# A change to a kernel

A Trainium2 kernel in Tile. Each change is traced through the code before it is run; then its result is given, and at the end why.

## The inputs

From the reference program:

~~~python
D_MODEL = 2048
BATCH = 1
SEQ = 256
DEPTH = 1
DEC_BATCH = 8
DEC_SEQ = 8
PAST_LEN = 2048
PAGE_SIZE = 128
META_TOKENS = 16
D_INNER = 2 * D_MODEL
SSD_HEAD_DIM = 64
SSD_HEADS = D_INNER // SSD_HEAD_DIM
SSD_STATE = 128
SSD_GROUPS = 8
SSD_CONV_W = 4
SSD_CHUNK = 128
SSD_CONV_DIM = D_INNER + 2 * SSD_GROUPS * SSD_STATE
SC_WIDTH = D_MODEL
SC_CONV_W = 3
PROJ_COLS = D_INNER + SSD_CONV_DIM + SSD_HEADS + 4 * SC_WIDTH + 2 * D_MODEL
EPS = 1e-6
kernel_name = "hybrid_ssd_shortconv_gated_decode_step"
_drawn_inputs = setup_inputs
def setup_inputs(seed: int = 0) -> dict:
    key = jax.random.key(seed)
    ks = jax.random.split(key, 24)
    f32 = jnp.float32
    nrm = lambda k, shp, s: jax.random.normal(k, shp, f32) * s
    dt0 = jnp.exp(jax.random.uniform(ks[10], (DEPTH, SSD_HEADS), f32,
                                     np.log(1e-3).astype(np.float32), np.log(1e-1).astype(np.float32)))
    dt_bias = dt0 + jnp.log(-jnp.expm1(-dt0))
    return {
        "x_prompt": nrm(ks[0], (BATCH, SEQ, D_MODEL), 1.0),
        "x_sample": nrm(ks[1], (DEC_BATCH, DEC_SEQ, D_MODEL), 1.0),
        "state_ssd_conv": nrm(ks[2], (DEPTH, DEC_BATCH, SSD_CONV_W - 1, SSD_CONV_DIM), 1.0),
        "state_ssm": nrm(ks[3], (DEPTH, DEC_BATCH, SSD_HEADS, SSD_HEAD_DIM, SSD_STATE), 0.5),
        "state_sconv": nrm(ks[4], (DEPTH, DEC_BATCH, SC_CONV_W - 1, SC_WIDTH), 1.0),
        "meta_tokens": nrm(ks[5], (META_TOKENS, D_MODEL), 1.0),
        "norm_w": 1.0 + nrm(ks[6], (DEPTH, D_MODEL), 0.02),
        "w_in": nrm(ks[7], (DEPTH, D_MODEL, PROJ_COLS), D_MODEL ** -0.5),
        "ssd_conv_w": nrm(ks[8], (DEPTH, SSD_CONV_W, SSD_CONV_DIM), SSD_CONV_W ** -0.5),
        "ssd_conv_b": nrm(ks[9], (DEPTH, SSD_CONV_DIM), 0.02),
        "dt_bias": dt_bias,
        "a_log": jnp.log(jax.random.uniform(ks[11], (DEPTH, SSD_HEADS), f32, 1.0, 16.0)),
        "d_skip": 1.0 + nrm(ks[12], (DEPTH, SSD_HEADS), 0.1),
        "ssd_norm_w": 1.0 + nrm(ks[13], (DEPTH, D_INNER), 0.02),
        "w_ssd_out": nrm(ks[14], (DEPTH, D_INNER, D_MODEL), D_INNER ** -0.5),
        "sconv_w": nrm(ks[15], (DEPTH, SC_CONV_W, SC_WIDTH), SC_CONV_W ** -0.5),
        "w_sconv_out": nrm(ks[16], (DEPTH, SC_WIDTH, D_MODEL), SC_WIDTH ** -0.5),
        "w_o": nrm(ks[17], (DEPTH, D_MODEL, D_MODEL), D_MODEL ** -0.5),
        "final_norm_w": 1.0 + nrm(ks[18], (D_MODEL,), 0.02),
    }
def setup_inputs(seed=0):
    import zlib
    import numpy as np
    out = dict(_drawn_inputs(seed))
    spreads = {}
    factors = {}
    for name, (base, spread) in spreads.items():
        noise = np.random.default_rng([zlib.crc32(name.encode()), seed]).standard_normal(out[name].shape)
        drawn = base * np.exp(spread * noise) if base else spread * noise
        out[name] = __import__('jax').numpy.asarray(drawn.astype(out[name].dtype))
    for name, factor in factors.items():
        out[name] = (out[name] * factor).astype(out[name].dtype)
    return out
~~~

## The kernel

This version passes the check below.

~~~python
from contextlib import ExitStack
import concourse.bass as bass
import concourse.tile as tile
from concourse import mybir
from concourse._compat import with_exitstack
F32 = mybir.dt.float32
F32R = mybir.dt.float32r
AF = mybir.ActivationFunctionType
ALU = mybir.AluOpType
PSUM = bass.MemoryType.PSUM
P = 128
T = 336
META = 16
TV = T - META
DM = 2048
KT = DM // P
NB = 8
NG = 8
NH = 64
HP = 64
EPS = 1e-6
NSTEP = 22
C_ID, C_U, C_M1, C_UQ, C_M1Q, C_ONE = 0, 128, 256, 384, 464, 544
C_SE, C_SY, C_SEG = 672, 800, 880
C_ALL = 888
V_CW, V_CB, V_NW, V_SNW, V_SCW, V_FW, V_D = 0, 192, 240, 256, 288, 336, 352
V_ALL = 384
def fb(ap):
    return ap.bitcast(F32)
def bc(ap, shape):
    return ap.to_broadcast(shape)
@with_exitstack
def tile_hybrid_step(ctx, tc, xT, w1, w2, wdt, wso, wsc, wo, cmask, vec, hvec, convst, sconvst, h0T,
                     yT, convo, ssmp, ssms, sconvo):
    nc = tc.nc
    mult, add, sub = ALU.mult, ALU.add, ALU.subtract
    keep = ctx.enter_context(tc.tile_pool(name="keep", bufs=1))
    wp = ctx.enter_context(tc.tile_pool(name="wp", bufs=3))
    ps = ctx.enter_context(tc.tile_pool(name="ps", bufs=2, space=PSUM))
    dr = ctx.enter_context(tc.tile_pool(name="dr", bufs=1, space=bass.MemoryType.DRAM))
    ac_d = [dr.tile([NH, n], F32, name=f"ac_d{c}") for c, n in enumerate((P, P, 80))]
    mb_d = dr.tile([KT, P, TV], F32, name="mb_d")
    sg_d = dr.tile([KT, P, TV], F32, name="sg_d")
    xq_d = [dr.tile([80, 4, 512], F32, name=f"xq_d{i}") for i in range(2)]
    bq_d = [dr.tile([80, 4, P], F32, name=f"bq_d{i}") for i in range(2)]
    V = keep.tile([P, V_ALL], F32, name="V")
    CR = keep.tile([P, C_ALL], F32R, name="CR")
    HV = keep.tile([NH, 2], F32, name="HV")
    SCS = keep.tile([P, KT, 9, 2], F32, name="SCS")
    ya = keep.tile([P, KT, T], F32, name="ya")
    hhi = keep.tile([P, KT, T], F32R, name="hhi")
    hlo = keep.tile([P, KT, T], F32R, name="hlo")
    CM = fb(CR)
    ident = CM[:, C_ID:C_ID + P]
    ones = CM[:, C_ONE:C_ONE + P]
    m1R, m1qR, onesR = CR[:, C_M1:C_M1 + P], CR[:80, C_M1Q:C_M1Q + 80], CR[:, C_ONE:C_ONE + P]
    uR, uqR = CR[:, C_U:C_U + P], CR[:80, C_UQ:C_UQ + 80]
    U, UQ = CM[:, C_U:C_U + P], CM[:80, C_UQ:C_UQ + 80]
    mhalf = keep.tile([P, 1], F32, name="mhalf")
    nc.vector.memset(mhalf, -0.5)
    def col(base, i):
        return V[:, base + i:base + i + 1]
    def wblk(src, n=1024):
        raw = wp.tile([P, 1024], F32, name="wraw")
        nc.sync.dma_start(raw[:, :n], src)
        hi = wp.tile([P, 1024], F32R, name="whi")
        nc.scalar.activation(hi[:, :n], raw[:, :n], AF.Copy)
        lo = wp.tile([P, 1024], F32R, name="wlo")
        nc.vector.tensor_tensor(lo[:, :n], raw[:, :n], fb(hi[:, :n]), sub)
        return hi, lo
    def mm(out, hi, lo, xh, xl, base, nk, k0, first, last, m=P):
        for k in range(nk):
            w = hi[:, base + k * m:base + k * m + m]
            nc.tensor.matmul(out, w, xh(k0 + k), start=first and k == 0, stop=False)
            nc.tensor.matmul(out, w, xl(k0 + k), start=False, stop=False)
        for k in range(nk):
            w = lo[:, base + k * m:base + k * m + m]
            nc.tensor.matmul(out, w, xh(k0 + k), start=False, stop=last and k == nk - 1)
    def unit(src, xh, xl, n):
        pt = ps.tile([P, 512], F32, name="pj")
        for half in range(2):
            hi, lo = wblk(src[:, half * 1024:half * 1024 + 1024])
            mm(pt[:, :n], hi, lo, xh, xl, 0, 8, half * 8, half == 0, half == 1)
        return pt[:, :n]
    def proj(src, t0):
        return unit(src, lambda k: hhi[:, k, t0:T], lambda k: hlo[:, k, t0:T], T - t0)
    def rstd(pool, sums, t0, inv, eps):
        nt, w = T - t0, T // 3
        spans = [(a, a + w) for a in (0, w, nt - w)]
        pt_ = ps.tile([P, 512], F32, name="ms")
        for c, (a, b) in enumerate(spans):
            for i, sq in enumerate(sums):
                nc.tensor.matmul(pt_[:w, c:c + 1], sq[:, a:b], ones[:, 0:1],
                                 start=i == 0, stop=i == len(sums) - 1)
        m = pool.tile([P, 3], F32, name="rs_m", bufs=1)
        r = pool.tile([P, 3], F32, name="rs_r", bufs=1)
        nc.vector.tensor_scalar(m[:w], pt_[:w, 0:3], inv, eps, mult, add)
        nc.gpsimd.tensor_tensor(r[:w], m[:w], bc(mhalf[:w], [w, 3]), ALU.pow)
        yield
        pb_ = ps.tile([P, 512], F32, name="ms")
        for c, (a, b) in enumerate(spans):
            dg = pool.tile([P, P], F32, name="rs_d", tag="cbm", bufs=2)
            nc.vector.tensor_scalar(dg[:w, :w], ident[:w, :w], r[:w, c:c + 1], None, mult)
            nc.tensor.matmul(pb_[:, a:b], ones[:w, :], dg[:w, :w], start=True, stop=True)
        yield
        return pb_[:, :nt]
    def eights(ap, w=8):
        return ap.rearrange("p (b t) -> p b t", t=w)
    def run(gen):
        while True:
            try:
                next(gen)
            except StopIteration as e:
                return e.value
    act = keep.tile([P, 3, NH], F32, name="act")
    dtt = keep.tile([P, 3, NH], F32, name="dtt")
    tet = keep.tile([P, 3, NH], F32, name="tet")
    eat = keep.tile([P, 3, NH], F32, name="eat")
    eaY = keep.tile([P, NH], F32, name="eaY")
    cdec = keep.tile([P, 2, NH], F32, name="cdec")
    decS = keep.tile([P, NB, NH], F32, name="decS")
    CH = ((0, P), (P, P), (2 * P, 80))
    with tc.tile_pool(name="pa", bufs=2) as pa:
        nc.sync.dma_start(V, vec)
        nc.sync.dma_start(ya[:, 0:2, :], xT[:, 0:2, :])
        wb = [[wblk(w2[16][:, 0:1024])], []]
        nc.sync.dma_start(ya[:, 2:4, :], xT[:, 2:4, :])
        nc.sync.dma_start(ya[:, 4:8, :], xT[:, 4:8, :])
        wb[1].append(wblk(w2[32][:, 0:1024]))
        nc.sync.dma_start(ya[:, 8:12, :], xT[:, 8:12, :])
        wb[0].append(wblk(w2[16][:, 1024:2048]))
        nc.sync.dma_start(ya[:, 12:16, :], xT[:, 12:16, :])
        wb[1].append(wblk(w2[32][:, 1024:2048]))
        nc.gpsimd.tensor_scalar(V[:, V_CW:V_CW + 240], V[:, V_CW:V_CW + 240], 0.5, None, mult)
        nc.gpsimd.tensor_scalar(V[:, V_SCW:V_SCW + 48], V[:, V_SCW:V_SCW + 48], 0.5, None, mult)
        uhi = pa.tile([P, KT, T], F32R, name="uhi", tag="vhi", bufs=1)
        ulo = pa.tile([P, KT, T], F32R, name="ulo", tag="vlo", bufs=1)
        for k in range(KT):
            nc.scalar.activation(uhi[:, k, :], ya[:, k, :], AF.Copy, scale=col(V_NW, k))
            nc.vector.scalar_tensor_tensor(ulo[:, k, :], ya[:, k, :], col(V_NW, k), fb(uhi[:, k, :]), mult, sub)
        pu = [ps.tile([P, 512], F32, name="pj") for _ in range(2)]
        for half in range(2):
            for k in range(8):
                for i in range(2):
                    hi, lo = wb[i][half]
                    kk = 8 * half + k
                    for j, (w, x) in enumerate(((hi, uhi), (hi, ulo), (lo, uhi))):
                        nc.tensor.matmul(pu[i][:, :T - 14], w[:, k * P:k * P + P], x[:, kk, 14:],
                                         start=kk == 0 and j == 0, stop=kk == 15 and j == 2)
        def uproj(src, t0):
            return unit(src, lambda k: uhi[:, k, t0:T], lambda k: ulo[:, k, t0:T], T - t0)
        def conv_in(j, pr, pre=None, fac=None):
            c_s = pa.tile([P, T - 14], F32, name="c_s")
            if fac is None:
                nc.scalar.activation(c_s, pre[0] if pre else pr(w2[16 + j], 14), AF.Copy)
            else:
                nc.vector.tensor_tensor(c_s, pr(w2[16 + j], 14), fac, mult)
            ph = pre[1] if pre else pr(w2[32 + j], 14)
            up = pa.tile([P, 338], F32, name="up")
            ups = eights(up[:, 258:338], 10)
            nc.vector.tensor_tensor(up[:, :258], c_s[:, :258], ph[:, :258], mult)
            nc.vector.tensor_tensor(ups[:, :, 2:10], eights(c_s[:, 258:]), eights(ph[:, 258:]), mult)
            return up, ups
        def conv_out(j, up, ups, z, b):
            nc.gpsimd.tensor_copy(ups[:, :, 0:2], SCS[:, j, 1:9, :])
            nc.gpsimd.tensor_copy(SCS[:, j, 0, :], up[:, 256:258])
            nc.gpsimd.tensor_copy(SCS[:, j, 1:9, :], ups[:, :, 8:10])
            uc = pa.tile([P, 336], F32, name="uc")
            nc.vector.tensor_scalar(uc, up[:, 0:336], col(V_SCW, 3 * j), None, mult)
            nc.vector.scalar_tensor_tensor(uc, up[:, 1:337], col(V_SCW, 3 * j + 1), uc, mult, add)
            nc.vector.scalar_tensor_tensor(uc, up[:, 2:338], col(V_SCW, 3 * j + 2), uc, mult, add)
            z = z()
            th = pa.tile([P, TV], F32, name="thz")
            nc.scalar.activation(th, z, AF.Tanh, scale=0.5)
            nc.vector.scalar_tensor_tensor(th, th, 1.0, z, add, mult)
            nc.vector.tensor_tensor(th, th, b(), mult)
            nc.vector.tensor_tensor(th[:, :256], th[:, :256], uc[:, :256], mult)
            nc.vector.tensor_tensor(eights(th[:, 256:]), eights(th[:, 256:]), eights(uc[:, 256:336], 10)[:, :, 2:10],
                                    mult)
            return th
        up0, ups0 = conv_in(0, None, [p[:, :T - 14] for p in pu])
        sacc = pa.tile([P, T], F32, name="sacc", bufs=1)
        for k in range(KT):
            sq = pa.tile([P, T], F32, name="sq") if k else sacc
            nc.scalar.activation(sq, ya[:, k, :], AF.Square)
            if k:
                nc.vector.tensor_tensor(sacc, sacc, sq, add)
        def consts(a, b):
            craw = wp.tile([P, 1024], F32, name="craw", tag="wraw")
            nc.sync.dma_start(craw[:, :b - a], cmask[:, a:b])
            nc.vector.tensor_copy(CR[:, a:b], craw[:, :b - a])
        consts(0, C_SE)
        rs = run(rstd(pa, [sacc], 0, 1.0 / DM, EPS))
        rsb = pa.tile([P, T], F32, name="rsb", bufs=1)
        nc.scalar.activation(rsb, rs, AF.Copy)
        rs2 = pa.tile([P, T], F32, name="rs2", bufs=1)
        nc.vector.tensor_tensor(rs2, rsb, rs, mult)
        def scaled(w, name, **kw):
            f = pa.tile([P, TV], F32, name=name, **kw)
            nc.vector.tensor_tensor(f, uproj(w, META), rsb[:, META:], mult)
            return f
        zf = [scaled(w2[48], "zf", bufs=1)]
        bf = [scaled(w2[0], "bf", bufs=1)]
        u1 = conv_in(1, uproj, fac=rs2[:, 14:])
        zf.append(scaled(w2[49], "zf1", tag="sq"))
        bf.append(scaled(w2[1], "bf1", tag="sq"))
        nc.sync.dma_start(SCS, sconvst)
        for k in range(KT):
            hf = ya[:, k, :]
            nc.vector.scalar_tensor_tensor(hf, hf, col(V_NW, k), rsb, mult, mult)
            nc.scalar.activation(hhi[:, k, :], hf, AF.Copy)
            nc.vector.tensor_tensor(hlo[:, k, :], hf, fb(hhi[:, k, :]), sub)
        nc.vector.tensor_tensor(up0[:, :258], up0[:, :258], rs2[:, 14:272], mult)
        nc.vector.tensor_tensor(ups0[:, :, 2:10], ups0[:, :, 2:10], eights(rs2[:, 272:]), mult)
        vhi = pa.tile([P, KT, TV], F32R, name="vhi", bufs=1)
        vlo = pa.tile([P, KT, TV], F32R, name="vlo", bufs=1)
        for j in range(KT):
            u = (up0, ups0) if j == 0 else u1 if j == 1 else conv_in(j, proj)
            if j == 3:
                nc.sync.dma_start(HV, hvec)
                consts(C_SE, C_ALL)
            th = conv_out(j, *u, lambda: zf[j] if j < len(zf) else proj(w2[48 + j], META),
                          lambda: bf[j] if j < len(bf) else proj(w2[j], META))
            nc.scalar.activation(vhi[:, j, :], th, AF.Copy)
            nc.vector.tensor_tensor(vlo[:, j, :], th, fb(vhi[:, j, :]), sub)
        nc.sync.dma_start(sconvo, SCS)
        def tables(pt):
            hi, lo = wblk(wdt)
            pd = ps.tile([P, 512], F32, name="pj")
            mm(pd[:NH, :T], hi, lo, lambda k: hhi[:, k, :], lambda k: hlo[:, k, :], 0, 16, 0, True, True, m=NH)
            yield
            x = pt.tile([NH, T], F32, name="x", bufs=1)
            nc.vector.tensor_scalar(x, pd[:NH, :T], HV[:, 0:1], None, add)
            na = pt.tile([NH, 1], F32, name="na", bufs=1)
            nc.scalar.activation(na, HV[:, 1:2], AF.Exp)
            ax = pt.tile([NH, T], F32, name="ax", bufs=1)
            nc.vector.tensor_scalar(ax, x, -1.0, None, mult)
            nc.vector.tensor_tensor(ax, ax, x, ALU.min)
            e = pt.tile([NH, T], F32, name="e", bufs=1)
            nc.scalar.activation(e, ax, AF.Exp)
            d = pt.tile([NH, T], F32, name="d", bufs=1)
            nc.vector.tensor_scalar(d, e, 2.0, None, add)
            nc.vector.reciprocal(d, d)
            s = pt.tile([NH, T], F32, name="s", bufs=1)
            nc.vector.tensor_tensor(s, e, d, mult)
            s2 = pt.tile([NH, T], F32, name="s2", bufs=1)
            nc.vector.tensor_tensor(s2, s, s, mult)
            acc = pt.tile([NH, T], F32, name="acc", bufs=1)
            nc.vector.tensor_scalar(acc, s2, 2.0 / 17.0, None, mult)
            for n in (15, 13, 11, 9, 7, 5, 3):
                nc.vector.scalar_tensor_tensor(acc, acc, 2.0 / n, s2, add, mult)
            nc.vector.scalar_tensor_tensor(acc, acc, 2.0, s, add, mult)
            dt = pt.tile([NH, T], F32, name="dt", bufs=1)
            nc.vector.scalar_tensor_tensor(dt, x, 0.0, acc, ALU.max, add)
            la = pt.tile([NH, T], F32, name="la", bufs=1)
            nc.vector.tensor_scalar(la, dt, na, -1.0, mult, mult)
            lah = pt.tile([P, 3, NH], F32R, name="lah", bufs=1)
            lal = pt.tile([P, 3, NH], F32R, name="lal", bufs=1)
            acT = pt.tile([NH, T], F32, name="acT", bufs=1)
            yield
            yield
            for c, (t0, n) in enumerate(CH):
                pp = ps.tile([P, 512], F32, name="ms")
                nc.tensor.transpose(pp[:n, 0:NH], dt[:, t0:t0 + n], ident[:NH, :NH])
                nc.tensor.transpose(pp[:n, NH:2 * NH], la[:, t0:t0 + n], ident[:NH, :NH])
                nc.vector.tensor_copy(dtt[:n, c, :], pp[:n, 0:NH])
                laf = pt.tile([P, NH], F32, name="laf")
                nc.vector.tensor_copy(laf[:n], pp[:n, NH:2 * NH])
                nc.vector.tensor_copy(lah[:n, c, :], laf[:n])
                nc.vector.tensor_tensor(lal[:n, c, :], laf[:n], fb(lah[:n, c, :]), sub)
                yield
                pe = ps.tile([P, 512], F32, name="ms")
                m1_, u_ = (m1R, uR) if c < 2 else (m1qR, uqR)
                for o, mk in ((0, m1_), (NH, u_)):
                    nc.tensor.matmul(pe[:n, o:o + NH], mk, lah[:n, c, :], start=True, stop=False)
                    nc.tensor.matmul(pe[:n, o:o + NH], mk, lal[:n, c, :], start=False, stop=True)
                nc.scalar.activation(tet[:n, c, :], pe[:n, 0:NH], AF.Exp)
                nc.scalar.activation(eat[:n, c, :], pe[:n, NH:2 * NH], AF.Exp)
                nc.vector.tensor_copy(act[:n, c, :], pe[:n, NH:2 * NH])
                pa_ = ps.tile([P, 512], F32, name="ms")
                nc.tensor.matmul(pa_[:NH, :n], lah[:n, c, :], u_, start=True, stop=False)
                nc.tensor.matmul(pa_[:NH, :n], lal[:n, c, :], u_, start=False, stop=True)
                nc.vector.tensor_copy(acT[:, t0:t0 + n], pa_[:NH, :n])
                nc.sync.dma_start(ac_d[c][:, :n], acT[:, t0:t0 + n])
                if c:
                    r = P if c == 1 else 16
                    pc = ps.tile([P, 512], F32, name="ms")
                    nc.tensor.matmul(pc[:, :NH], onesR[:r, :], lah[:r, c, :], start=True, stop=False)
                    nc.tensor.matmul(pc[:, :NH], onesR[:r, :], lal[:r, c, :], start=False, stop=True)
                    nc.scalar.activation(cdec[:, c - 1, :], pc[:, :NH], AF.Exp)
                yield
            seg = CM[:80, C_SEG:C_SEG + NB].unsqueeze(2)
            pc = ps.tile([P, 512], F32, name="ms")
            for i, l in enumerate((lah, lal)):
                rr = pt.tile([80, NB, NH], F32R, name=f"rr{i}", bufs=1)
                nc.gpsimd.tensor_tensor(rr, bc(seg, [80, NB, NH]),
                                        bc(fb(l[:80, 2, :]).unsqueeze(1), [80, NB, NH]), mult)
                nc.tensor.matmul(pc, onesR[:80, :], rr.rearrange("p b h -> p (b h)"), start=i == 0, stop=i == 1)
            nc.scalar.activation(decS.rearrange("p b h -> p (b h)"), pc, AF.Exp)
            pc = ps.tile([P, 512], F32, name="ms")
            nc.tensor.matmul(pc[:, 0:NH], CM[:80, C_SE:C_SE + P], eat[:80, 2, :], start=True, stop=True)
            nc.vector.tensor_copy(eaY, pc[:, 0:NH])
            yield
        tab = tables(pa)
        for m in range(KT):
            pg = proj(w2[80 + m], META)
            th = pa.tile([P, TV], F32, name="thg", tag="thz")
            nc.scalar.activation(th, pg, AF.Tanh, scale=0.5)
            py = unit(wsc[m], lambda k: vhi[:, k, :], lambda k: vlo[:, k, :], TV)
            nc.vector.scalar_tensor_tensor(th, th, 1.0, py, add, mult)
            nc.sync.dma_start(mb_d[m], th)
            next(tab, None)
        for _ in tab:
            pass
    def hv(ap, g):
        return ap[:, 8 * g:8 * g + 8].unsqueeze(2)
    with tc.tile_pool(name="pb", bufs=2) as pb:
        pads = [pb.tile([P, 363], F32, name=f"pad{i}", bufs=1) for i in range(2)]
        for pd_ in pads:
            nc.vector.memset(pd_[:, 0:3], 0.0)
        npad = [0]
        CZ = pb.tile([P, 256], F32, name="CZ", bufs=1)
        nc.gpsimd.memset(CZ, 0.0)
        czs = CZ.rearrange("p (q w) -> p q w", w=64)
        def conv_tile(src, j, t0, out, cs):
            pp = proj(src, t0)
            pad = pads[npad[0] % 2]
            npad[0] += 1
            smp = pad[:, 275:363].rearrange("p (b t) -> p b t", t=11)
            nc.scalar.activation(pad[:, 3 + t0:275], pp[:, :272 - t0], AF.Copy)
            nc.scalar.activation(smp[:, :, 3:11], pp[:, 272 - t0:].rearrange("p (b t) -> p b t", t=8), AF.Copy)
            nc.gpsimd.tensor_copy(smp[:, :, 0:3], cs[:, 1:9, :])
            nc.gpsimd.tensor_copy(cs[:, 0, :], pad[:, 272:275])
            nc.gpsimd.tensor_copy(cs[:, 1:9, :], smp[:, :, 8:11])
            i0 = META if t0 else 0
            acc = pb.tile([P, 360], F32, name="cacc")
            nc.scalar.activation(acc[:, i0:], pad[:, i0:360], AF.Identity, bias=col(V_CB, j), scale=col(V_CW, 4 * j))
            for k in range(1, 4):
                nc.vector.scalar_tensor_tensor(acc[:, i0:], pad[:, i0 + k:360 + k], col(V_CW, 4 * j + k),
                                               acc[:, i0:], mult, add)
            th = pb.tile([P, 360], F32, name="cth", bufs=1)
            nc.scalar.activation(th[:, i0:], acc[:, i0:], AF.Tanh)
            nc.vector.scalar_tensor_tensor(out[:, i0:272], th[:, i0:272], 1.0, acc[:, i0:272], add, mult)
            nc.vector.scalar_tensor_tensor(
                out[:, 272:].rearrange("p (b t) -> p b t", t=8),
                th[:, 272:360].rearrange("p (b t) -> p b t", t=11)[:, :, 3:11], 1.0,
                acc[:, 272:360].rearrange("p (b t) -> p b t", t=11)[:, :, 3:11], add, mult)
        def conv_units(g, st):
            cs = pb.tile([P, 6, 9, 3], F32, name="cs")
            nc.sync.dma_start(cs, convst[:, g])
            BT = st["BT"] = pb.tile([P, T], F32, name="BT")
            conv_tile(w1[64 + g], 32 + g, 0, BT, cs[:, 4])
            yield
            CT = st["CT"] = pb.tile([P, T], F32, name="CT")
            conv_tile(w1[72 + g], 40 + g, 12, CT, cs[:, 5])
            nc.gpsimd.memset(CT[:, 0:META], 0.0)
            yield
            xs = st["xs"] = pb.tile([P, 4, T], F32, name="xs")
            for t in range(4):
                conv_tile(w1[32 + 4 * g + t], 4 * g + t, 0, xs[:, t, :], cs[:, t])
                yield
            nc.sync.dma_start(convo[:, g], cs)
        def z_units(g, st):
            st["zs"] = []
            for t in range(4):
                pz = proj(w1[4 * g + t], META)
                z = pb.tile([P, TV], F32, name="zs", bufs=4)
                nc.scalar.activation(z, pz, AF.Tanh, scale=0.5)
                nc.vector.scalar_tensor_tensor(z, z, 1.0, pz, add, mult)
                st["zs"].append(z)
                yield
        def big(tag, bufs, dt=F32):
            return pb.tile([P, 512], dt, name=tag, bufs=bufs)
        def split(ap, w=HP):
            return ap.rearrange("p (h e) -> p h e", e=w)
        def ssd(g, st):
            BT, CT, xs = st["BT"], st["CT"], st["xs"]
            for s_ in range(2):
                nc.gpsimd.tensor_copy(czs[:, :, 40 * s_:40 * s_ + 8],
                                      CT[:, 272:336].rearrange("p (q w) -> p q w", w=16)[:, :, 8 * s_:8 * s_ + 8])
            h0, h0t = [], []
            ys = [pb.tile([P, T], F32, name="ys", bufs=4) for _ in range(4)]
            W, xdt, xe, bt, cbm, hst = ([None] * 3 for _ in range(6))
            W[0], W[1] = (pb.tile([P, 8, P], F32, name="W") for _ in range(2))
            W[2] = pb.tile([P, 8, 80], F32, name="W2", bufs=1)
            E = pb.tile([P, 8, P], F32, name="E", bufs=1)
            E2 = pb.tile([P, 8, META], F32, name="E2", bufs=1)
            for c, (t0, n) in enumerate(CH):
                nc.sync.dma_start(W[c], ac_d[c][8 * g:8 * g + 8, :].partition_broadcast(P))
            def rows(c):
                t0, n = CH[c]
                pp = ps.tile([P, 512], F32, name="ms")
                for t in range(4):
                    nc.tensor.transpose(pp[:n, t * P:t * P + P], xs[:, t, t0:t0 + n], ident)
                pq = ps.tile([P, 512], F32, name="ms")
                nc.tensor.transpose(pq[:n, 0:P], BT[:, t0:t0 + n], ident)
                nc.tensor.matmul(pq[:n, P:P + n], BT[:, t0:t0 + n], CT[:, t0:t0 + n], start=True, stop=True)
                xdt[c] = big("xdt", 3)
                nc.vector.tensor_tensor(split(xdt[c][:n]), split(pp[:n]), bc(hv(dtt[:n, c, :], g), [n, 8, HP]), mult)
                bt[c] = pb.tile([P, P], F32, name="bt", bufs=3)
                nc.scalar.activation(bt[c][:n], pq[:n, 0:P], AF.Copy)
                cbm[c] = pb.tile([P, P], F32, name="cbm")
                nc.vector.tensor_tensor(cbm[c][:n, :n], pq[:n, P:P + n], U if c < 2 else UQ, mult)
            def decay(c):
                n, w = CH[c][1], W[c]
                if c == 1:
                    nc.scalar.activation(E, w, AF.Exp)
                if c == 2:
                    nc.scalar.activation(E2, w[:, :, :META], AF.Exp)
                for h in range(8):
                    nc.vector.tensor_scalar(w[:n, h, :n], w[:n, h, :n], act[:n, c, 8 * g + h:8 * g + h + 1], 0.0,
                                            sub, ALU.min)
                nc.scalar.activation(w[:n, :, :n], w[:n, :, :n], AF.Exp)
            def weights(c):
                n, w = CH[c][1], W[c]
                nc.vector.tensor_tensor(w[:n, :, :n], w[:n, :, :n], bc(cbm[c][:n, :n].unsqueeze(1), [n, 8, n]), mult)
                xe[c] = big("xe", 2)
                nc.gpsimd.tensor_tensor(split(xe[c][:n]), split(xdt[c][:n]), bc(hv(tet[:n, c, :], g), [n, 8, HP]), mult)
                if c == 1:
                    nc.gpsimd.tensor_tensor(E, E, bc(CT[:, P:2 * P].unsqueeze(1), [P, 8, P]), mult)
                if c == 2:
                    nc.gpsimd.tensor_tensor(E2, E2, bc(CT[:, 2 * P:272].unsqueeze(1), [P, 8, META]), mult)
            def carry(c):
                hst[c] = hn = big("hst", 2)
                if c:
                    nc.gpsimd.tensor_tensor(split(hn), split(hst[c - 1]), bc(hv(cdec[:, c - 1, :], g), [P, 8, HP]),
                                            mult)
            def state(c, lhs, rhs, tag):
                if tag == "yb":
                    pst = ps.tile([P, 2, 512], F32, name=tag, bufs=1)[:, 0, :]
                else:
                    pst = ps.tile([P, 512], F32, name=tag)
                nc.tensor.matmul(pst, lhs, rhs, start=True, stop=True)
                if c:
                    nc.vector.tensor_tensor(hst[c], hst[c], pst, add)
                else:
                    nc.scalar.activation(hst[c], pst, AF.Copy)
            def shrink(b0, b1):
                for b in range(b0, b1):
                    nc.gpsimd.tensor_tensor(split(h0[b]), split(h0[b]), bc(hv(decS[:, b, :], g), [P, 8, HP]), mult)
            rows(0)
            yield
            decay(0)
            yield
            rows(1)
            for u in range(4):
                h = pb.tile([P, 2, 512], F32, name="h0", bufs=4)
                nc.sync.dma_start(h, h0T[g, :, 2 * u:2 * u + 2, :])
                h0 += [h[:, 0, :], h[:, 1, :]]
                h0t.append(h)
            yield
            weights(0)
            yield
            decay(1)
            yield
            carry(0)
            state(0, bt[0], xe[0], "sg")
            rows(2)
            yield
            carry(1)
            weights(1)
            yield
            decay(2)
            yield
            state(1, bt[1], xe[1], "sg")
            po = ps.tile([P, 512], F32, name="ms")
            for s_ in range(2):
                for q in range(4):
                    nc.tensor.matmul(po[32 * q:32 * q + 32], CZ[:, 64 * q + 32 * s_:64 * q + 32 * s_ + 32],
                                     h0[2 * q + s_], start=s_ == 0, stop=s_ == 1)
            yield
            weights(2)
            yo = big("xe", 2)
            nc.vector.tensor_tensor(split(yo), split(po), bc(hv(eaY, g), [P, 8, HP]), mult)
            shrink(0, 2)
            yield
            carry(2)
            shrink(2, 4)
            yield
            yb = ps.tile([P, 2, 512], F32, name="yb", bufs=1)
            yq = ps.tile([P, 512], F32, name="sg")
            for c, (t0, n) in enumerate(CH):
                y = yb[:, c, :] if c < 2 else yq
                off = [None, (hst[0], E, P), (hst[1], E2, META)][c]
                for t in range(4):
                    lhs = [(xdt[c][:n], W[c][:n, :, :n], n)] + ([off] if c else [])
                    for i, (x, w, m) in enumerate(lhs):
                        for q in range(2):
                            h = 2 * t + q
                            nc.tensor.matmul(y[q * HP:(q + 1) * HP, t * n:t * n + m],
                                             x[:, h * HP:(h + 1) * HP], w[:, h, :], start=t == 0 and i == 0,
                                             stop=t == 3 and i == len(lhs) - 1 and c < 2)
            for t in range(4):
                nc.tensor.matmul(yq[:, t * 80:t * 80 + 80], yo[:, t * P:t * P + P], CM[:, C_SY:C_SY + 80],
                                 start=False, stop=t == 3)
            for t in range(4):
                nc.vector.scalar_tensor_tensor(eights(ys[t][:, :256], P), eights(xs[:, t, :256], P),
                                               col(V_D, 4 * g + t), yb[:, :, t * P:t * P + P], mult, add)
            yield
            xe2 = pb.tile([P, 2, 512], F32R, name="xe2", tag="E", bufs=1)
            nc.scalar.activation(xe2[:80, 0, :], xe[2][:80], AF.Copy)
            bhh = pb.tile([P, 2, P], F32R, name="bhh", bufs=1)
            nc.scalar.activation(bhh[:80, 0, :], bt[2][:80], AF.Copy)
            for t in range(4):
                nc.vector.scalar_tensor_tensor(ys[t][:, 256:], xs[:, t, 256:], col(V_D, 4 * g + t),
                                               yq[:, t * 80:t * 80 + 80], mult, add)
            nc.vector.tensor_tensor(xe2[:80, 1, :], xe[2][:80], fb(xe2[:80, 0, :]), sub)
            nc.vector.tensor_tensor(bhh[:80, 1, :], bt[2][:80], fb(bhh[:80, 0, :]), sub)
            shrink(4, 6)
            yield
            xq, bq = xq_d[g % 2], bq_d[g % 2]
            for r in range(2):
                nc.sync.dma_start(xq[:, 2 * r:2 * r + 2, :], fb(xe2[:80]))
                nc.sync.dma_start(bq[:, r:r + 3:2, :], fb(bhh[:80]))
            zs = st["zs"]
            for t in range(4):
                nc.vector.tensor_tensor(ys[t][:, META:], ys[t][:, META:], zs[t], mult)
                nc.scalar.activation(zs[t], ys[t][:, META:], AF.Square)
            shrink(6, 8)
            yield
            x3 = big("xdt", 3, F32R)
            b3 = pb.tile([P, P], F32R, name="b3", bufs=1)
            xh = pb.tile([P, 2, 512], F32R, name="xh", tag="W")
            bh = pb.tile([P, 2, P], F32R, name="bh", bufs=1)
            for d, q in ((x3, xq), (b3, bq)):
                nc.sync.dma_start(fb(d[:64]), q[:16].rearrange("p r c -> (p r) c"))
            for d, q in ((xh, xq), (bh, bq)):
                for u in range(2):
                    nc.sync.dma_start(fb(d[:, u, :]), q[16 + 32 * u:48 + 32 * u].rearrange("p r c -> (p r) c"))
            for t in range(1, 4):
                nc.gpsimd.tensor_tensor(zs[0], zs[0], zs[t], add)
            yield
            yield
            norm = rstd(pb, [zs[0]], META, 1.0 / 512, 4.0 * EPS)
            next(norm)
            yield
            state(2, b3[:64], x3[:64], "yb")
            nc.sync.dma_start(ssmp[g], hst[2])
            for u in range(2):
                up = [ps.tile([P, 512], F32, name="sg" if b % 2 else "ms") for b in range(4)]
                for b in range(4):
                    q = slice(32 * b, 32 * b + 32)
                    nc.tensor.matmul(up[b], bh[q, u, :], xh[q, u, :], start=True, stop=True)
                for b in range(4):
                    nc.vector.tensor_tensor(h0[4 * u + b], h0[4 * u + b], up[b], add)
                yield
                if u == 0:
                    rs = run(norm)
                for b in range(2):
                    nc.sync.dma_start(ssms[g, :, 4 * u + 2 * b:4 * u + 2 * b + 2, :], h0t[2 * u + b])
                yield
                if u == 0:
                    yh = pb.tile([P, 4, TV], F32R, name="yh", bufs=1)
                    yl = pb.tile([P, 4, TV], F32R, name="yl", bufs=1)
                    for t in range(4):
                        y = ys[t][:, META:]
                        nc.vector.scalar_tensor_tensor(y, y, col(V_SNW, 4 * g + t), rs, mult, mult)
                        nc.scalar.activation(yh[:, t, :], y, AF.Copy)
                        nc.vector.tensor_tensor(yl[:, t, :], y, fb(yh[:, t, :]), sub)
                    yield
            st["y"] = (yh, yl)
            yield
        def out_units(g, st):
            yh, yl = st["y"]
            for mp in range(8):
                hi, lo = wblk(wso[g, mp])
                for i in range(2):
                    m = 2 * mp + i
                    pp = ps.tile([P, 512], F32, name="pj")
                    mm(pp[:, :TV], hi, lo, lambda k: yh[:, k, :], lambda k: yl[:, k, :], 512 * i, 4, 0, True, True)
                    if g == 0:
                        nc.scalar.activation(ya[:, m, :TV], pp[:, :TV], AF.Copy)
                    else:
                        nc.vector.tensor_tensor(ya[:, m, :TV], ya[:, m, :TV], pp[:, :TV], add)
                yield
        def gate_units(m0, m1):
            for m in range(m0, m1):
                pg = proj(w2[64 + m], META)
                if m < KT // 2:
                    th = pb.tile([P, 360], F32, name="cacc")[:, :TV]
                else:
                    th = pb.tile([P, TV], F32, name="zs", bufs=4)
                nc.scalar.activation(th, pg, AF.Tanh, scale=0.5)
                if m < KT // 2:
                    nc.sync.dma_start(sg_d[m], th)
                else:
                    merge(m, th)
                yield
        def merge(m, th):
            mt = pb.tile([P, T], F32, name="ys", bufs=4)[:, :TV]
            nc.sync.dma_start(mt, mb_d[m])
            nc.vector.scalar_tensor_tensor(th, th, 1.0, ya[:, m, :TV], add, mult)
            nc.vector.tensor_tensor(ya[:, m, :TV], th, mt, add)
        def weave(units, steps, lead, n):
            done = 0
            for i, _ in enumerate(units):
                if i < lead:
                    continue
                want = (i + 1 - lead) * NSTEP / max(n - lead, 1)
                while done < want and next(steps, "end") != "end":
                    done += 1
            for _ in steps:
                pass
        from itertools import chain
        S = [{} for _ in range(NG)]
        for _ in conv_units(0, S[0]):
            pass
        for g in range(NG):
            parts = [z_units(g, S[g])]
            n = 4
            if g:
                parts.append(out_units(g - 1, S[g - 1]))
                n += 8
            if g in (0, NG - 1):
                parts.append(gate_units(0, 4) if g == 0 else gate_units(4, 8))
                n += 4
            if g < NG - 1:
                parts.append(conv_units(g + 1, S[g + 1]))
                n += 6
            weave(chain(*parts), ssd(g, S[g]), 0, n)
        for mp, _ in enumerate(out_units(NG - 1, S[NG - 1])):
            if mp < 4:
                for m in (2 * mp, 2 * mp + 1):
                    th = pb.tile([P, TV], F32, name="zs", bufs=4)
                    nc.sync.dma_start(th, sg_d[m])
                    merge(m, th)
        for _ in gate_units(8, KT):
            pass
    with tc.tile_pool(name="pc", bufs=3) as pc_:
        for m in range(KT):
            nc.scalar.activation(hhi[:, m, :TV], ya[:, m, :TV], AF.Copy)
            nc.vector.tensor_tensor(hlo[:, m, :TV], ya[:, m, :TV], fb(hhi[:, m, :TV]), sub)
        sacc = pc_.tile([P, TV], F32, name="sacc", bufs=1)
        for m in range(KT):
            xr = pc_.tile([P, TV], F32, name="xr")
            nc.sync.dma_start(xr, xT[:, m, META:])
            po = unit(wo[m], lambda k: hhi[:, k, :TV], lambda k: hlo[:, k, :TV], TV)
            nc.vector.scalar_tensor_tensor(ya[:, m, :TV], po, 0.5, xr, mult, add)
            sq = pc_.tile([P, TV], F32, name="sqf") if m else sacc
            nc.scalar.activation(sq, ya[:, m, :TV], AF.Square)
            if 0 < m < KT - 1:
                nc.gpsimd.tensor_tensor(sacc, sacc, sq, add)
        rs = run(rstd(pc_, [sacc, sq], META, 1.0 / DM, EPS))
        rsb = pc_.tile([P, TV], F32, name="rsb", bufs=1)
        for q in range(8):
            for m in (2 * q, 2 * q + 1):
                if q % 3 == 2:
                    fx = pc_.tile([P, TV], F32, name="fx", bufs=4)
                    nc.scalar.activation(fx, ya[:, m, :TV], AF.Copy, scale=col(V_FW, m))
                    nc.gpsimd.tensor_tensor(ya[:, m, :TV], fx, rsb, mult)
                else:
                    nc.vector.scalar_tensor_tensor(ya[:, m, :TV], ya[:, m, :TV], col(V_FW, m), rs, mult, mult)
                if q == 0:
                    nc.sync.dma_start(yT[:, m, :], ya[:, m, :TV])
            if q:
                nc.sync.dma_start(yT[:, 2 * q:2 * q + 2, :], ya[:, 2 * q:2 * q + 2, :TV])
            else:
                nc.scalar.activation(rsb, rs, AF.Copy)
def _constants():
    import numpy as np
    c = np.zeros((P, C_ALL), np.float32)
    i = np.arange(P)
    c[:, C_ID:C_ID + P] = np.eye(P)
    c[:, C_U:C_U + P] = i[:, None] <= i[None]
    c[:, C_M1:C_M1 + P] = i[:, None] > i[None]
    q = np.arange(80)
    seg = np.where(q < 16, 0, 1 + (q - 16) // 8)
    same = seg[:, None] == seg[None]
    c[:80, C_UQ:C_UQ + 80] = (q[:, None] <= q[None]) & same
    c[:80, C_M1Q:C_M1Q + 80] = (q[:, None] > q[None]) & same
    c[:, C_ONE:C_ONE + P] = 1
    b, r, t = i // 32, i % 32 // 8, i % 8
    ok = r < 2
    to = (16 + 16 * b + 8 * r + t)[ok]
    c[to, C_SE + i[ok]] = 1
    c[i[ok], C_SY + to] = 1
    for s in range(NB):
        c[16 + 8 * s:24 + 8 * s, C_SEG + s] = 1
    return c
def _conv_order():
    import numpy as np
    g = np.arange(NG)[:, None]
    return np.concatenate([4 * g + np.arange(4), 32 + g, 40 + g], 1)
def _arrays(i):
    import numpy as np
    i = {k: np.asarray(v) for k, v in i.items()}
    f = np.ascontiguousarray
    x = np.concatenate([i["meta_tokens"], i["x_prompt"][0], i["x_sample"].reshape(64, DM)], 0)
    w = i["w_in"][0]
    def ptiles(v):
        return v.reshape(-1, P).T
    def wt(a):
        n = a.shape[1] // P
        return f(a.reshape(a.shape[0] // P, P, n, P).transpose(2, 1, 0, 3)).reshape(n, P, -1)
    vec = np.concatenate([
        i["ssd_conv_w"][0].reshape(4, 48, P).transpose(2, 1, 0).reshape(P, 192),
        ptiles(i["ssd_conv_b"][0]), ptiles(i["norm_w"][0]), ptiles(i["ssd_norm_w"][0]),
        i["sconv_w"][0].reshape(3, KT, P).transpose(2, 1, 0).reshape(P, 48),
        ptiles(i["final_norm_w"]), ptiles(np.repeat(i["d_skip"][0], HP))], 1)
    cst = np.zeros((P, NG, 6, 9, 3), np.float32)
    cst[:, :, :, 1:] = i["state_ssd_conv"][0].reshape(NB, 3, 48, P).transpose(3, 2, 0, 1)[:, _conv_order()]
    sst = np.zeros((P, KT, 9, 2), np.float32)
    sst[:, :, 1:] = i["state_sconv"][0].reshape(NB, 2, KT, P).transpose(3, 2, 0, 1)
    return {
        "xT": f(x.reshape(T, KT, P).transpose(2, 1, 0)),
        "w1": wt(w[:, :10240]),
        "w2": wt(w[:, 10304:]),
        "wdt": f(w[:, 10240:10304].reshape(KT, P, NH).transpose(1, 0, 2)).reshape(P, KT * NH),
        "wso": f(i["w_ssd_out"][0].reshape(8, 4, P, 8, 2, P).transpose(0, 3, 2, 4, 1, 5)).reshape(8, 8, P, 1024),
        "wsc": wt(i["w_sconv_out"][0]),
        "wo": wt(i["w_o"][0]),
        "cmask": _constants(),
        "vec": f(vec),
        "hvec": f(np.stack([i["dt_bias"][0], i["a_log"][0]], 1)),
        "convst": cst,
        "sconvst": sst,
        "h0T": f(i["state_ssm"][0].reshape(NB, NG, 512, P).transpose(1, 3, 0, 2)),
    }
_OUTS = [("yT", (P, KT, TV)), ("convo", (P, NG, 6, 9, 3)), ("ssmp", (NG, P, 512)),
         ("ssms", (NG, P, NB, 512)), ("sconvo", (P, KT, 9, 2))]
def _build(shapes):
    import concourse.bacc as _bacc
    import concourse.tile as _tile
    nc = _bacc.Bacc("TRN2", target_bir_lowering=False, num_devices=1)
    args = [nc.dram_tensor(n, s, F32, kind="ExternalInput").ap() for n, s in shapes]
    args += [nc.dram_tensor(n, s, F32, kind="ExternalOutput").ap() for n, s in _OUTS]
    with _tile.TileContext(nc) as tc:
        tile_hybrid_step(tc, *args)
    return nc
def kernel(**inputs):
    import numpy as np
    from concourse.bass_utils import run_bass_kernel_spmd as _run
    arrays = _arrays(inputs)
    nc = _build([(n, a.shape) for n, a in arrays.items()])
    r = _run(nc, [arrays], core_ids=[0]).results[0]
    f = np.ascontiguousarray
    y = r["yT"].transpose(2, 1, 0).reshape(TV, DM)
    conv = np.empty((9, 3, 48, P), np.float32)
    conv[:, :, _conv_order()] = r["convo"].transpose(3, 4, 1, 2, 0)
    conv = conv.reshape(9, 3, 48 * P)
    sconv = r["sconvo"].transpose(2, 3, 1, 0).reshape(9, 2, DM)
    ssmp = r["ssmp"].transpose(0, 2, 1).reshape(1, 1, NH, HP, P)
    ssms = r["ssms"].transpose(2, 0, 3, 1).reshape(1, NB, NH, HP, P)
    return (f(y[:256])[None], f(y[256:]).reshape(NB, 8, DM),
            f(conv[0])[None, None], f(ssmp), f(sconv[0])[None, None],
            f(conv[1:])[None], f(ssms), f(sconv[1:])[None])
~~~

## The check

Each version is built for the chip and then run in the instruction-level simulator with its race detector on. The run must end, and the outputs must be finite and agree with the reference within bounds. A version can fail by a data race, a semaphore race, a deadlock, NaN or inf, wrong values, a read of memory that it has not written, or a refusal by the build. The simulator fills memory that was never written with NaN and refuses most reads of bytes that still belong to an earlier tile. Tile gives a tile its slot at its first write; tiles of one tag take their slots in the order in which the code first writes them, while other ready work may be reordered; a deadlock over slots is found when the kernel is built.

## Change 1, to the kernel above

~~~diff
--- before.py
+++ after.py
@@ -19,6 +19,7 @@
 NH = 64
 HP = 64
 EPS = 1e-6
+WARM = 8
 NSTEP = 22
 C_ID, C_U, C_M1, C_UQ, C_M1Q, C_ONE = 0, 128, 256, 384, 464, 544
 C_SE, C_SY, C_SEG = 672, 800, 880
@@ -121,40 +122,61 @@
     decS = keep.tile([P, NB, NH], F32, name="decS")
     CH = ((0, P), (P, P), (2 * P, 80))
     with tc.tile_pool(name="pa", bufs=2) as pa:
-        nc.sync.dma_start(V, vec)
-        nc.sync.dma_start(ya[:, 0:2, :], xT[:, 0:2, :])
-        wb = [[wblk(w2[16][:, 0:1024])], []]
-        nc.sync.dma_start(ya[:, 2:4, :], xT[:, 2:4, :])
-        nc.sync.dma_start(ya[:, 4:8, :], xT[:, 4:8, :])
-        wb[1].append(wblk(w2[32][:, 0:1024]))
-        nc.sync.dma_start(ya[:, 8:12, :], xT[:, 8:12, :])
-        wb[0].append(wblk(w2[16][:, 1024:2048]))
-        nc.sync.dma_start(ya[:, 12:16, :], xT[:, 12:16, :])
-        wb[1].append(wblk(w2[32][:, 1024:2048]))
-        nc.gpsimd.tensor_scalar(V[:, V_CW:V_CW + 240], V[:, V_CW:V_CW + 240], 0.5, None, mult)
-        nc.gpsimd.tensor_scalar(V[:, V_SCW:V_SCW + 48], V[:, V_SCW:V_SCW + 48], 0.5, None, mult)
+        warm = pa.tile([P, 256], F32, name="warm", bufs=1)
+        nc.vector.memset(warm, 0.0)
+        nc.scalar.activation(warm[:, 0:1], warm[:, 1:2], AF.Copy)
+        pw = ps.tile([P, 512], F32, name="ms")
+        for _ in range(WARM):
+            nc.tensor.matmul(pw[:, :P], warm[:, P:], warm[:, :P], start=True, stop=True)
         uhi = pa.tile([P, KT, T], F32R, name="uhi", tag="vhi", bufs=1)
         ulo = pa.tile([P, KT, T], F32R, name="ulo", tag="vlo", bufs=1)
+        first = [(w2[16], 14), (w2[32], 14), (w2[48], META)]
+        wb = [tuple(wp.tile([P, 1024], d, name=n) for n, d in (("wraw", F32), ("whi", F32R), ("wlo", F32R)))
+              for _ in first]
+        pu = [ps.tile([P, 512], F32, name=n) for n in ("pj", "pj", "ms")]
+        def lw(a, b):
+            for (src, _), (raw, hi, lo) in zip(first, wb):
+                o = slice(a % 1024, a % 1024 + b - a)
+                nc.sync.dma_start(raw[:, o], src[:, a:b])
+        def lx(a, b):
+            nc.sync.dma_start(ya[:, a:b, :], xT[:, a:b, :])
+        def wsplit(a, b):
+            for raw, hi, lo in wb:
+                o = slice(a % 1024, a % 1024 + b - a)
+                nc.scalar.activation(hi[:, o], raw[:, o], AF.Copy)
+                nc.vector.tensor_tensor(lo[:, o], raw[:, o], fb(hi[:, o]), sub)
+        nc.sync.dma_start(V[:, V_NW:V_NW + KT], vec[:, V_NW:V_NW + KT])
+        lx(0, 1)
+        lw(0, 256)
+        lx(1, 2)
+        lw(256, 512)
+        lx(2, 4)
+        lw(512, 1024)
+        lx(4, 6)
+        lx(6, 8)
+        edge = {0: (0, 256), 2: (256, 512), 4: (512, 1024), 8: (1024, 1536), 12: (1536, 2048)}
         for k in range(KT):
             nc.scalar.activation(uhi[:, k, :], ya[:, k, :], AF.Copy, scale=col(V_NW, k))
             nc.vector.scalar_tensor_tensor(ulo[:, k, :], ya[:, k, :], col(V_NW, k), fb(uhi[:, k, :]), mult, sub)
-        pu = [ps.tile([P, 512], F32, name="pj") for _ in range(2)]
-        for half in range(2):
-            for k in range(8):
-                for i in range(2):
-                    hi, lo = wb[i][half]
-                    kk = 8 * half + k
-                    for j, (w, x) in enumerate(((hi, uhi), (hi, ulo), (lo, uhi))):
-                        nc.tensor.matmul(pu[i][:, :T - 14], w[:, k * P:k * P + P], x[:, kk, 14:],
-                                         start=kk == 0 and j == 0, stop=kk == 15 and j == 2)
+            if k in edge:
+                if k >= 8:
+                    lw(*edge[k])
+                    lx(k, k + 4)
+                wsplit(*edge[k])
+            for (_, t0), p, (raw, hi, lo) in zip(first, pu, wb):
+                for j, (w, x) in enumerate(((hi, uhi), (hi, ulo), (lo, uhi))):
+                    o = k % 8 * P
+                    nc.tensor.matmul(p[:, :T - t0], w[:, o:o + P], x[:, k, t0:],
+                                     start=k == 0 and j == 0, stop=k == 15 and j == 2)
+        nc.sync.dma_start(V[:, 0:V_NW], vec[:, 0:V_NW])
+        nc.sync.dma_start(V[:, V_NW + KT:], vec[:, V_NW + KT:])
+        nc.gpsimd.tensor_scalar(V[:, V_CW:V_NW], V[:, V_CW:V_NW], 0.5, None, mult)
+        nc.gpsimd.tensor_scalar(V[:, V_SCW:V_SCW + 48], V[:, V_SCW:V_SCW + 48], 0.5, None, mult)
         def uproj(src, t0):
             return unit(src, lambda k: uhi[:, k, t0:T], lambda k: ulo[:, k, t0:T], T - t0)
-        def conv_in(j, pr, pre=None, fac=None):
+        def conv_in(j, pr, pre=None):
             c_s = pa.tile([P, T - 14], F32, name="c_s")
-            if fac is None:
-                nc.scalar.activation(c_s, pre[0] if pre else pr(w2[16 + j], 14), AF.Copy)
-            else:
-                nc.vector.tensor_tensor(c_s, pr(w2[16 + j], 14), fac, mult)
+            nc.scalar.activation(c_s, pre[0] if pre else pr(w2[16 + j], 14), AF.Copy)
             ph = pre[1] if pre else pr(w2[32 + j], 14)
             up = pa.tile([P, 338], F32, name="up")
             ups = eights(up[:, 258:338], 10)
@@ -178,30 +200,36 @@
             nc.vector.tensor_tensor(eights(th[:, 256:]), eights(th[:, 256:]), eights(uc[:, 256:336], 10)[:, :, 2:10],
                                     mult)
             return th
-        up0, ups0 = conv_in(0, None, [p[:, :T - 14] for p in pu])
+        up0, ups0 = conv_in(0, None, [p[:, :T - 14] for p in pu[:2]])
         sacc = pa.tile([P, T], F32, name="sacc", bufs=1)
         for k in range(KT):
             sq = pa.tile([P, T], F32, name="sq") if k else sacc
             nc.scalar.activation(sq, ya[:, k, :], AF.Square)
             if k:
-                nc.vector.tensor_tensor(sacc, sacc, sq, add)
+                nc.gpsimd.tensor_tensor(sacc, sacc, sq, add)
         def consts(a, b):
             craw = wp.tile([P, 1024], F32, name="craw", tag="wraw")
             nc.sync.dma_start(craw[:, :b - a], cmask[:, a:b])
             nc.vector.tensor_copy(CR[:, a:b], craw[:, :b - a])
         consts(0, C_SE)
-        rs = run(rstd(pa, [sacc], 0, 1.0 / DM, EPS))
+        zf = [pa.tile([P, TV], F32, name="zf", bufs=1)]
+        nc.scalar.activation(zf[0], pu[2][:, :TV], AF.Copy)
+        bf = [pa.tile([P, TV], F32, name="bf", bufs=1)]
+        nc.scalar.activation(bf[0], uproj(w2[0], META), AF.Copy)
+        norm = rstd(pa, [sacc], 0, 1.0 / DM, EPS)
+        next(norm)
+        up1, ups1 = conv_in(1, uproj)
+        rs = run(norm)
         rsb = pa.tile([P, T], F32, name="rsb", bufs=1)
         nc.scalar.activation(rsb, rs, AF.Copy)
         rs2 = pa.tile([P, T], F32, name="rs2", bufs=1)
         nc.vector.tensor_tensor(rs2, rsb, rs, mult)
+        for f in (zf[0], bf[0]):
+            nc.vector.tensor_tensor(f, f, rsb[:, META:], mult)
         def scaled(w, name, **kw):
             f = pa.tile([P, TV], F32, name=name, **kw)
             nc.vector.tensor_tensor(f, uproj(w, META), rsb[:, META:], mult)
             return f
-        zf = [scaled(w2[48], "zf", bufs=1)]
-        bf = [scaled(w2[0], "bf", bufs=1)]
-        u1 = conv_in(1, uproj, fac=rs2[:, 14:])
         zf.append(scaled(w2[49], "zf1", tag="sq"))
         bf.append(scaled(w2[1], "bf1", tag="sq"))
         nc.sync.dma_start(SCS, sconvst)
@@ -209,13 +237,14 @@
             hf = ya[:, k, :]
             nc.vector.scalar_tensor_tensor(hf, hf, col(V_NW, k), rsb, mult, mult)
             nc.scalar.activation(hhi[:, k, :], hf, AF.Copy)
-            nc.vector.tensor_tensor(hlo[:, k, :], hf, fb(hhi[:, k, :]), sub)
-        nc.vector.tensor_tensor(up0[:, :258], up0[:, :258], rs2[:, 14:272], mult)
-        nc.vector.tensor_tensor(ups0[:, :, 2:10], ups0[:, :, 2:10], eights(rs2[:, 272:]), mult)
+            (nc.gpsimd if k % 3 == 2 else nc.vector).tensor_tensor(hlo[:, k, :], hf, fb(hhi[:, k, :]), sub)
+        for u_, us in ((up0, ups0), (up1, ups1)):
+            nc.vector.tensor_tensor(u_[:, :258], u_[:, :258], rs2[:, 14:272], mult)
+            nc.vector.tensor_tensor(us[:, :, 2:10], us[:, :, 2:10], eights(rs2[:, 272:]), mult)
         vhi = pa.tile([P, KT, TV], F32R, name="vhi", bufs=1)
         vlo = pa.tile([P, KT, TV], F32R, name="vlo", bufs=1)
         for j in range(KT):
-            u = (up0, ups0) if j == 0 else u1 if j == 1 else conv_in(j, proj)
+            u = (up0, ups0) if j == 0 else (up1, ups1) if j == 1 else conv_in(j, proj)
             if j == 3:
                 nc.sync.dma_start(HV, hvec)
                 consts(C_SE, C_ALL)
~~~

### Trace

1. The diff, hunk by hunk.
 - `WARM = 8` is a new constant.
 - Start of `pa`: new tile `warm` [P,256] and PSUM tile `pw` (tag `ms`) with eight matmuls. Three `wraw`/`whi`/`wlo` triples are allocated directly, and `pu` becomes two `pj` and one `ms`. Helpers `lw`, `lx`, `wsplit` are added; `V` and `xT` are loaded in pieces.
 - Main loop over `k`: loads and splits are driven by `edge`, and three projections are interleaved. The rest of `V` and its halving follow the loop.
 - `conv_in` loses `fac`.
 - The `sacc` sum moves to gpsimd; `zf[0]` comes from `pu[2]`, `bf[0]` from `uproj`; `rstd` is split around `conv_in(1, uproj)`; `zf[0]`, `bf[0]` are scaled later.
 - Every third `hlo` goes to gpsimd; `up0` and `up1` are both scaled by `rs2`; `u1` becomes `(up1, ups1)`.

2. Warm-up. Are all of the bytes read written? `nc.vector.memset(warm, 0.0)` covers 256 columns. The activation reads column 1 and writes column 0; the matmuls read columns 128–255 and 0–127. Each is N=128 fp32, 512 bytes of a 2 KiB bank, with `start=True`, and `pw` is never read. This closes on the memset.

3. PSUM slots. Tags are `pj` 2 banks, `ms` 2, `sg` 2 and `yb` 2, eight in all. `pw` takes the first `ms` slot and `pu[2]` the second. The next `ms` tile is `pt_` in `rstd`, which can take `pw`'s slot; `pb_` can take the slot of `pu[2]`, whose only reader, `nc.scalar.activation(zf[0], pu[2][:, :TV], AF.Copy)`, is written before it. No cycle arises. `pu[0]` and `pu[1]` are drained by `conv_in(0, ...)` before `uproj(w2[0], META)` wants a `pj` slot. Three accumulation groups are open at once, but in three distinct banks, so the clearing of `has_written` over a whole bank, which the Trainium skill's PSUM page states, does not cross them.

4. Weight pieces. `edge` runs by hand: k=0 gives columns 0–255 (blocks for k=0,1); k=2 gives 256–511 (k=2,3); k=4 gives 512–1023 (k=4..7); k=8 gives source 1024–1535 into `o` = 0–511; k=12 gives 1536–2047 into 512–1023. Matmul offset `o = k % 8 * P` at k=8 is 0, at k=11 is 384, at k=15 is 896. For k<8 the `lw` calls precede the loop; for k=8 and 12 `lw` stands directly before `wsplit`. Reuse of raw columns 0–511 at k=8 follows the splits at k=0 and k=2 in program order, and `hi`/`lo` columns 0–511 were last read by matmuls of k=0..3, also earlier, so Tile's dependencies on the same tile order them. The weights close.

5. Activations: who writes `ya[:, k, :]` before its first read? Before the loop the calls are `lx(0, 1)`, `lx(1, 2)`, `lx(2, 4)`, `lx(4, 6)`, `lx(6, 8)`. These write k = 0..7 and nothing above. Inside the loop the body begins with `nc.scalar.activation(uhi[:, k, :], ya[:, k, :], AF.Copy, scale=col(V_NW, k))` and the `ulo` line, and only afterwards comes `if k in edge:` with `lx(k, k + 4)`.
 - Trip k=0: `ya[:, 0]` was loaded by `lx(0, 1)`. Written.
 - Trip k=7: `ya[:, 7]` was loaded by `lx(6, 8)`. Written.
 - Trip k=8: the activation and the `ulo` line read `ya[:, 8, :]`; the only load of that row block, `lx(8, 12)`, is issued later in the same trip. Not written yet.
 - Trips k=9, 10, 11: loaded by `lx(8, 12)` in trip 8. Written.
 - Trip k=12: reads `ya[:, 12, :]`, loaded only by `lx(12, 16)` afterwards. Not written yet.
 - Trip k=15: written in trip 12.

6. Could something else have filled `ya[:, 8, :]` or let the load move ahead? `ya` is a `keep` tile with `bufs=1`, and no line before the loop writes it other than the `lx` calls. The old code loaded `ya[:, 8:12, :]` and `ya[:, 12:16, :]` ahead of its loop; those lines are removed. Reordering cannot rescue it: the read precedes the write in program order, so Tile records a write-after-read and holds the DMA of `lx(8, 12)` until both readers are done. The order is therefore fixed, not racing, and it is the wrong one: k=8 reads never-written SBUF on every schedule. The simulator has NaN there; `uhi[:, 8]` and `ulo[:, 8]` would carry it into all three `pu` accumulations.

7. `V` pieces. `col(V_NW, k)` reads columns 240–255, written by the first small DMA. Columns 0–239 and 256–383 arrive after the loop, and their first uses (the two gpsimd halvings, then `conv_out`) come later. `V_CW:V_NW` is 0:240, the old `V_CW + 240`. This closes.

8. gpsimd moves. `sacc`, `sq`, `ya`, `hhi`, `hlo` are all SBUF; the Trainium skill's PSUM page bars GpSimd only from PSUM. Legal.

9. `rstd` split. `next(norm)` runs through the `pow` on `r`; `ones` and `ident` come from `consts(0, C_SE)`, placed earlier. The delayed scaling is algebraically the same: `zf[0]` and `bf[0]` are multiplied by `rsb`, and both `up` tiles by `rs2`, the product of two scales. `up` has two slots, held by `up0` and `up1` until trips 0 and 1 of the `j` loop; `conv_in(2)` needs a slot after trip 0's readers. No deadlock is seen. The columns `ups[:, :, 0:2]` are left out of the scaling and filled in `conv_out`.

10. Weights pool afterwards: `craw` and the `wblk` tiles take `wraw` slots once the three first triples are done; their last uses all precede. Space grows by `warm`, 1 KiB per partition, while the other new names replace equal ones, so no total is formed here.

11. Weighing. Everything else traced closes. The reads of `ya[:, 8, :]` and `ya[:, 12, :]` ahead of their only loads are certain on every schedule and met in the first phase of the run. The forecast is a failure on a read of memory that was never written, with NaN as its downstream trace if the run were to go on.

Verdict before the run: it reads memory that it has not written, or goes out of bounds (chance of passing: 3 in 100).

### Result

The version read memory that it had not written, or went out of bounds.

~~~text
RuntimeError: Attempt to read data for sbuf tensor ya_79 (id: 10) accessed memory that's uninitialized
~~~

## Trying a fix

Steps 5 and 6 found this fault: `ya_79` (id: 10) is the `keep` tile `ya`, and trip 8 is the first whose reads precede `lx(k, k + 4)`. Trip 12 has the same slip. The load must stand ahead of both readers in each trip.

~~~diff
--- before.py
+++ after.py
@@ -157,4 +157,6 @@
         edge = {0: (0, 256), 2: (256, 512), 4: (512, 1024), 8: (1024, 1536), 12: (1536, 2048)}
         for k in range(KT):
+            if k in (8, 12):
+                lx(k, k + 4)
             nc.scalar.activation(uhi[:, k, :], ya[:, k, :], AF.Copy, scale=col(V_NW, k))
             nc.vector.scalar_tensor_tensor(ulo[:, k, :], ya[:, k, :], col(V_NW, k), fb(uhi[:, k, :]), mult, sub)
@@ -162,5 +164,4 @@
                 if k >= 8:
                     lw(*edge[k])
-                    lx(k, k + 4)
                 wsplit(*edge[k])
             for (_, t0), p, (raw, hi, lo) in zip(first, pu, wb):
~~~

Trip 8 now loads rows 8 to 11 and trip 12 rows 12 to 15 before their first readers, so every row of `ya` is written before it is read. No tile, slot or byte is added, and the weight loads keep their order. What remains is a later fault that this one hid, perhaps in the split `rstd` or the delayed scaling; the trace closes on both, so the risk is small. Chance of passing: 93 in 100.

The patched version passed the check.

The pass confirms that loading rows 8 to 11 and 12 to 15 ahead of their readers closes the fault; the patched version was not run on a chip. It cures the fault and adds no more order than the reads need. It gives up no part of the change: the weight pieces and the three interleaved projections stay. The two trips were mended together, so the run tests neither alone.

## Why change 1 failed

The rule comes from the code: each `ya[:, k, :]` must be loaded, in program order, before the loop body reads it, because a dependency keeps a load behind a reader written ahead of it. Before the change, all of `ya` was loaded ahead of the loop.

A chip would be harmed too: by the code, `uhi[:, 8]`, `ulo[:, 8]`, `uhi[:, 12]` and `ulo[:, 12]` would be built from leftover SBUF and enter all three `pu` sums (not run).

The trace in hindsight. Step 5 decided it, by listing which `lx` call fills each k. Step 6 closed the escape by reordering; both hold. The message confirms the tile but names no trip, so k = 8 as the first read remains likely. One detail of step 4 needs correcting: in the failing version `lw` does not stand directly before `wsplit`, since `lx(k, k + 4)` stands between them.

The other closings, on the raw-half reuse, the `ms` slots, the `V` pieces, the moves to gpsimd and the split `rstd`, concern lines that the patched version keeps, and its pass agrees with them in the simulator. Step 10 formed no space total; that pass shows that the build accepted the space.

To carry over. When up-front loads are moved into a loop, list for each trip which load fills the slice the trip reads, and check that it stands before the first read in program order, above all in the trip that issues it.
